# A change to a kernel

A Trainium2 kernel in Tile. Each change is traced through the code before it is run; then its result is given, and at the end why.

## The inputs

From the reference program:

~~~python
D_MODEL = 1024
BATCH = 1
SEQ = 256
DEPTH = 2
N_HEADS_MLA = 8
MLA_QK_NOPE = 64
MLA_QK_ROPE = 32
MLA_V = 64
MLA_Q_RANK = 768
MLA_KV_RANK = 256
MLA_QK = MLA_QK_NOPE + MLA_QK_ROPE
N_HEADS_SB = 8
SB_HEAD = 64
N_HEADS_MOBA = 8
MOBA_HEAD = 64
MOBA_BLOCK = 256
MOBA_TOPK = 3
MOBA_Q_CHUNK = 32
Q_BLOCK = 128
ROPE_THETA = 500000.0
PARTIAL_ROPE_DIM = MOBA_HEAD // 4
D_FF = 4 * D_MODEL
N_BRANCH = 3
EPS = 1e-6
NEG_INF = -1e30
W_MLA = N_HEADS_MLA * MLA_V
W_SB = N_HEADS_SB * SB_HEAD
W_MOBA = N_HEADS_MOBA * MOBA_HEAD
IN_SPLITS = (MLA_Q_RANK, MLA_KV_RANK, MLA_QK_ROPE, 3 * W_SB, 3 * W_MOBA, N_BRANCH * D_MODEL)
D_IN = sum(IN_SPLITS)
SPLIT_POINTS = [int(v) for v in np.cumsum(IN_SPLITS)[:-1]]
HEAD_DIM = 64
FOX_HEADS = 4
NSA_HEADS = 8
NSA_KV_GROUPS = 2
DIL_HEADS = 4
MIX_WIDTH = (FOX_HEADS + NSA_HEADS + DIL_HEADS) * HEAD_DIM
DIL_PATTERNS = ((128, 1), (512, 4), (2048, 16))
ROPE_DIM = HEAD_DIM // 4
CMP_BLOCK = 32
CMP_STRIDE = 16
CMP_HIDDEN = 4 * HEAD_DIM
def setup_inputs(seed=0):
    out = dict(first_inputs(seed))
    for name, value in second_inputs(seed + 1).items():
        if name != "x":
            out[name + "_2"] = value
    return out
def setup_inputs(seed=0):
    import zlib
    import numpy as np
    out = dict(_drawn_inputs(seed))
    spreads = {}
    factors = {'norm1_g': 4.941,
     'norm2_g': 2.817,
     'q_norm_g': 8.0,
     'kv_norm_g': 8.0,
     'b_nsa_gate_2': 22.605,
     'cmp_pos_k_2': 8.0,
     'conv_b_2': 5.143}
    for name, (base, spread) in spreads.items():
        noise = np.random.default_rng([zlib.crc32(name.encode()), seed]).standard_normal(out[name].shape)
        drawn = base * np.exp(spread * noise) if base else spread * noise
        out[name] = __import__('jax').numpy.asarray(drawn.astype(out[name].dtype))
    for name, factor in factors.items():
        out[name] = (out[name] * factor).astype(out[name].dtype)
    return out
~~~

## The kernel

This version passes the check below.

~~~python
import math
import numpy as np
import concourse.bass as bass
import concourse.tile as tile
from concourse import mybir
F32 = mybir.dt.float32
I32 = mybir.dt.int32
R = mybir.dt.float32r
AF = mybir.ActivationFunctionType
OP = mybir.AluOpType
AX = mybir.AxisListType.X
P = 128
S = 256
D = 1024
EPS = 1e-6
BIG = 1e30
THETA = 500000.0
FFC = 22
def shape_consts():
    p = np.arange(P)[:, None]
    f = np.arange(P)[None, :]
    out = {}
    out["ident"] = (p == f).astype(np.float32)
    diag = np.where(f > p, BIG, 0.0)
    out["cmask"] = np.concatenate([diag, np.zeros((P, P)), diag], 1)
    def count(q, k):
        d = q - k
        ok = d >= 0
        return (ok & (d <= 128)).astype(int) + (ok & (d % 4 == 0) & (d <= 512)) + (ok & (d % 16 == 0) & (d <= 2048))
    def dil(q, k):
        n = count(q, k)
        return np.where(n > 0, -np.log(np.maximum(n, 1)), BIG)
    k2 = np.arange(S)[None, :]
    out["dmask"] = np.concatenate([dil(p, f), dil(p + P, k2)], 1)
    strict = np.where(f <= p, -BIG, 0.0)
    out["zmask"] = np.concatenate([strict, np.zeros((P, P)), strict], 1)
    out["tri"] = (p >= f).astype(np.float32)
    out["upper"] = np.concatenate([(p <= f), np.ones((P, P))], 1)
    out["quad"] = np.repeat((p % 32 == 0).astype(np.float32), P, 1)
    n = np.arange(16)[None, :]
    bad = [np.where((16 * n + 31 <= p + t * P) & (n < 15), 0.0, BIG) for t in range(2)]
    out["nmask"] = np.concatenate(bad, 1)
    out["nvalid"] = np.concatenate([(b == 0).astype(np.float32) for b in bad], 1)
    out["hblk"] = (p // 16 == np.arange(8)[None, :]).astype(np.float32)
    inv32 = THETA ** (-np.arange(0, 32, 2) / 32.0)
    inv16 = THETA ** (-np.arange(0, 16, 2) / 16.0)
    first, second = np.concatenate([inv32, inv16] * 2), np.concatenate([inv16] * 2)
    out["inv"] = np.repeat(np.concatenate([first, second])[None, :], P, 0)
    off = np.concatenate([[0.0] * 24, [0.5] * 24] * 2 + [[0.0] * 8, [0.5] * 8] * 2)
    out["half"] = np.repeat(off[None, :], P, 0)
    return {k: np.ascontiguousarray(v, np.float32) for k, v in out.items()}
CONST_AT = {}
_at = 0
for _k, _v in shape_consts().items():
    CONST_AT[_k] = (_at, _v.shape[1])
    _at += _v.shape[1]
CONST_W = _at
def const_array():
    return np.ascontiguousarray(np.concatenate(list(shape_consts().values()), 1), np.float32)
class Net:
    def __init__(self, tc, ctx, T, out):
        self.tc, self.nc, self.T, self.out = tc, tc.nc, T, out
        pool = lambda **k: ctx.enter_context(tc.tile_pool(**k))
        self.cp = pool(name="cp", bufs=1)
        self.wp = pool(name="wp", bufs=3)
        self.sp = pool(name="sp", bufs=2)
        self.bp = None
        self.phase = "init"
        self.nw = 4
        self.mods, self.todo = {}, []
        self.pp = pool(name="pp", bufs=4, space=bass.MemoryType.PSUM)
        self.n = 0
    def nm(self, s):
        self.n += 1
        return f"{s}.{self.phase}_{self.n}"
    def t(self, tag, shape, dt=F32, bufs=2):
        return self.sp.tile(list(shape), dt, name=self.nm(tag), tag=tag, bufs=bufs)
    def b(self, tag, shape, dt=F32, bufs=1):
        return self.bp.tile(list(shape), dt, name=self.nm(tag), tag=tag, bufs=bufs)
    def g2(self, shape=(P, 512), dt=F32):
        return self.sp.tile(list(shape), dt, name=self.nm("g2"), tag="g2", bufs=8)
    def at(self):
        return self.pp.tile([P, 512], F32, name=self.nm("at"), tag="at", bufs=4)
    def acc(self):
        return self.pp.tile([P, 512], F32, name=self.nm("acc"), tag="acc", bufs=4)
    def act(self, out, in_, func=AF.Copy, **k):
        return self.nc.scalar.activation(out, in_, func, **k)
    def tt(self, out, a, b, op):
        return self.nc.vector.tensor_tensor(out, a, b, op=op)
    def ts(self, out, a, s1, op0, s2=None, op1=None):
        if op1 is None:
            return self.nc.vector.tensor_scalar(out, a, s1, None, op0=op0)
        return self.nc.vector.tensor_scalar(out, a, s1, s2, op0=op0, op1=op1)
    def stt(self, out, a, s, b, op0, op1):
        return self.nc.vector.scalar_tensor_tensor(out, a, s, b, op0=op0, op1=op1)
    def mm(self, out, l, r, start, stop):
        self.nc.tensor.matmul(out, l, r, start=start, stop=stop)
    def split(self, H, L, src):
        self.act(H, src)
        self.tt(L, src, H.bitcast(F32), OP.subtract)
    def wload(self, parts, kc, n):
        raw = self.wp.tile([P, kc, n], F32, name=self.nm("wr"), tag="wr", bufs=3)
        for sl, ap in parts:
            self.nc.sync.dma_start(raw[sl], ap)
        return raw
    def granule(self, raw):
        shape = [P] + list(raw.shape[1:])
        H = self.wp.tile(shape, R, name=self.nm("wh"), tag="wh", bufs=self.nw)
        L = self.wp.tile(shape, R, name=self.nm("wl"), tag="wl", bufs=self.nw)
        self.split(H, L, raw)
        return H, L
    def wsplit(self, raw, kc, n):
        out = []
        step = max(1, 1024 // n)
        for a in range(0, kc, step):
            m = min(step, kc - a)
            H, L = self.granule(raw[:, a:a + m, :])
            out += [(H[:, i, :], L[:, i, :]) for i in range(m)]
        return out
    def piece(self, W, k0, kc, c0, n):
        src = W[k0 * P:(k0 + kc) * P, c0:c0 + n].rearrange("(k p) c -> p k c", p=P)
        return self.wload([(slice(0, P), src)], kc, n)
    def weights(self, W, k0, kc, c0, n):
        return self.wsplit(self.piece(W, k0, kc, c0, n), kc, n)
    def mm3_rows(self, out, x, xk, w, wk, n, t, first, last, c0=0):
        xs = slice(t * P, (t + 1) * P)
        (xh, xl), (wh, wl) = x, w[wk]
        self.mm(out, xh[:, xk, xs], wh[:, c0:c0 + n], first, False)
        self.mm(out, xh[:, xk, xs], wl[:, c0:c0 + n], False, False)
        self.mm(out, xl[:, xk, xs], wh[:, c0:c0 + n], False, last)
    def mm3_cols(self, out, x, xk, w, wk, first, last):
        (xh, xl), (wh, wl) = x, w
        self.mm(out, wh[:, wk, :], xh[:, xk, :], first, False)
        self.mm(out, wh[:, wk, :], xl[:, xk, :], False, False)
        self.mm(out, wl[:, wk, :], xh[:, xk, :], False, last)
    def rows_product(self, x, x0, K, W, c0, n, evac):
        step = 4 if n > 256 else 8
        ps = [self.acc() for _ in range(2)]
        for k0 in range(0, K, step):
            kc = min(step, K - k0)
            w = self.weights(W, k0, kc, c0, n)
            for t in range(2):
                for k in range(kc):
                    self.mm3_rows(ps[t][:, :n], x, x0 + k0 + k, w, k, n, t, k0 + k == 0, k0 + k == K - 1)
        for t in range(2):
            evac(t, ps[t][:, :n])
    def cols_product(self, x, K, W, c0, psum=None):
        raw = self.piece(W, 0, K, c0, 256)
        ps = (psum or self.acc)()
        for m in range(2):
            w = self.granule(raw[:, :, m * P:(m + 1) * P])
            for k in range(K):
                self.mm3_cols(ps[:, m * S:(m + 1) * S], x, k, w, k, k == 0, k == K - 1)
        return ps
    def out_product(self, acc, x, xk, w, first, last):
        for k in range(len(w)):
            for t in range(2):
                for h in range(2):
                    self.mm3_rows(acc[t][h], x, xk + k, w, k, 512, t, first and k == 0, last and k == len(w) - 1, h * 512)
    def new_acc(self):
        return [[self.acc() for _ in range(2)] for _ in range(2)]
    def setup(self):
        nc, cp = self.nc, self.cp
        nc.scalar.preload_act_table_set("natural_log_exp_and_others")
        cst = cp.tile([P, CONST_W], F32, name="cst", tag="cst")
        nc.scalar.dma_start(cst, self.T["consts"])
        self.c = {k: cst[:, a:a + w] for k, (a, w) in CONST_AT.items()}
        self.ident = self.c["ident"]
        self.eps = cp.tile([P, 1], F32, name="eps", tag="eps")
        nc.vector.memset(self.eps, EPS)
        self.one = cp.tile([P, 1], F32, name="one", tag="one")
        nc.vector.memset(self.one, 1.0)
        self.x = []
        for t in range(2):
            xt = cp.tile([P, D], F32, name=f"x{t}", tag=f"x{t}")
            nc.scalar.dma_start(xt, self.T["x"][0, t * P:(t + 1) * P, :])
            self.x.append(xt)
    def columns(self):
        T, nc = self.T, self.nc
        self.col = {}
        for tag, names in (("col0", ("norm1_g", "norm2_g", "b_ada")),
                           ("col1", ("q_norm_g", "kv_norm_g", "attn_pre_norm_2", "ffn_pre_norm_2"))):
            st = self.g2((P, P))
            at, spans = 0, []
            for n in names:
                m = T[n].shape[0] * T[n].shape[1] // P
                nc.gpsimd.dma_start(st[at:at + m, :], T[n].rearrange("l (k p) -> (l k) p", p=P))
                spans.append((n, at, m))
                at += m
            ps = self.at()
            nc.tensor.transpose(ps[:, 0:at], st[0:at, :], self.ident[0:at, 0:at])
            col = self.cp.tile([P, at], F32, name=tag, tag=tag)
            nc.vector.tensor_copy(col, ps[:, 0:at])
            for n, a, m in spans:
                self.col[n] = [col[:, a + l * m // 2:a + (l + 1) * m // 2] for l in range(2)]
    def rope_tables(self):
        nc, cp = self.nc, self.cp
        N = 128
        ang = self.g2((P, N))
        inv = self.c["inv"]
        for at, n, i0, pos in ((0, 48, 0, "positions"), (96, 16, 48, "positions_2")):
            pi = self.t("posi", [P, 2], I32, 2)
            for t in range(2):
                nc.gpsimd.dma_start(pi[:, t:t + 1], self.T[pos][0, t * P:(t + 1) * P])
            pf = self.t("posf", [P, 2], F32, 2)
            nc.vector.tensor_copy(pf, pi)
            for t in range(2):
                self.ts(ang[:, at + t * n:at + (t + 1) * n], inv[:, i0:i0 + n], pf[:, t:t + 1], OP.mult)
        off = self.c["half"]
        k = self.g2((P, N))
        r = self.g2((P, N))
        q = self.g2((P, N))
        magic = 1.5 * 2.0 ** 23
        c1 = 3.140625
        c2 = round((math.pi - c1) * 2.0 ** 22) / 2.0 ** 22
        c3 = math.pi - c1 - c2
        def rnd(x):
            self.ts(x, x, magic, OP.add)
            self.ts(x, x, -magic, OP.add)
        self.stt(k, ang, 1.0 / math.pi, off, OP.mult, OP.add)
        rnd(k)
        self.stt(r, k, -c1, ang, OP.mult, OP.add)
        self.stt(r, k, -c2, r, OP.mult, OP.add)
        self.stt(r, k, -c3, r, OP.mult, OP.add)
        self.stt(r, off, math.pi, r, OP.mult, OP.add)
        self.ts(q, k, 0.5, OP.mult)
        rnd(q)
        self.stt(k, q, -2.0, k, OP.mult, OP.add)
        self.tt(k, k, k, OP.mult)
        self.ts(k, k, -2.0, OP.mult, 1.0, OP.add)
        self.tt(k, k, r, OP.mult)
        self.tt(r, r, r, OP.mult)
        f = math.factorial
        self.ts(q, r, -1.0 / f(11), OP.mult)
        for c in (1.0 / f(9), -1.0 / f(7), 1.0 / f(5), -1.0 / f(3)):
            self.stt(q, q, c, r, OP.add, OP.mult)
        self.stt(q, q, 1.0, k, OP.add, OP.mult)
        tabs = []
        for name, at, step, s0, c0, half in (("rt0", 0, 48, 0, 24, 16), ("rt1", 0, 48, 16, 40, 8), ("rt2", 96, 16, 0, 8, 8)):
            CS = cp.tile([P, 2, half], F32, name=name + "c", tag=name + "c")
            SN = cp.tile([P, 2, 2, half], F32, name=name + "s", tag=name + "s")
            v = q[:, at:at + 2 * step].rearrange("p (t n) -> p t n", t=2)
            nc.vector.tensor_copy(CS, v[:, :, c0:c0 + half])
            nc.vector.tensor_copy(SN[:, :, 1, :], v[:, :, s0:s0 + half])
            self.ts(SN[:, :, 0, :], v[:, :, s0:s0 + half], -1.0, OP.mult)
            tabs.append((CS, SN, half))
        self.rope_mla, self.rope_mb, self.rope_2 = tabs
    def rope(self, x1, x2, g, tab, t):
        CS, SN, half = tab
        cos = CS[:, t, None, :].to_broadcast([P, g, half])
        nsn = SN[:, t, None, 0, :].to_broadcast([P, g, half])
        sn = SN[:, t, None, 1, :].to_broadcast([P, g, half])
        a = self.t("ropea", [P, g, half], F32, 1)
        b = self.t("ropeb", [P, g, half], F32, 1)
        self.tt(a, x2, nsn, OP.mult)
        self.tt(b, x1, sn, OP.mult)
        self.tt(x1, x1, cos, OP.mult)
        self.tt(x2, x2, cos, OP.mult)
        self.tt(x1, x1, a, OP.add)
        self.tt(x2, x2, b, OP.add)
    def bcast(self, src, n, tag="mod", bufs=2):
        b = (self.b if tag == "bcs" else self.t)(tag, [P, n], F32, bufs)
        self.nc.gpsimd.dma_start(b, src[None, :].to_broadcast([P, n]))
        return b
    def rstd(self, parts, width, junk):
        ss = self.t("ss", [P, 8], F32, 4)
        for i, (a, j) in enumerate(zip(parts, junk)):
            self.act(j, a, AF.Square, accum_out=ss[:, i:i + 1])
        if len(parts) == 2:
            self.tt(ss[:, 0:1], ss[:, 0:1], ss[:, 1:2], OP.add)
        self.act(ss[:, 2:3], ss[:, 0:1], AF.Ln, scale=1.0 / width, bias=self.eps)
        self.ts(ss[:, 4:5], ss[:, 0:1], 1.0 / width, OP.mult, EPS, OP.add)
        self.act(ss[:, 3:4], ss[:, 2:3], AF.Exp, scale=-0.5)
        r = ss[:, 3:4]
        self.stt(ss[:, 5:6], r, ss[:, 4:5], r, OP.mult, OP.mult)
        self.ts(ss[:, 5:6], ss[:, 5:6], -0.5, OP.mult, 1.5, OP.add)
        self.tt(ss[:, 6:7], ss[:, 5:6], r, OP.mult)
        return ss[:, 6:7]
    def to_hT(self, H, L, src, t, gain, shift=None):
        n = src.shape[1] // P
        for a in range(0, n, 4):
            b = min(n, a + 4)
            ps = self.at()
            h = self.g2((P, 4, P))
            for i in range(a, b):
                self.nc.tensor.transpose(ps[:, (i - a) * P:(i - a + 1) * P], src[:, i * P:(i + 1) * P], self.ident)
            for i in range(a, b):
                o, p = h[:, i - a, :], ps[:, (i - a) * P:(i - a + 1) * P]
                g = gain[:, i:i + 1]
                if i % 2:
                    if shift is None:
                        self.act(o, p, AF.Copy, scale=g)
                    else:
                        self.act(o, p, AF.Identity, scale=g, bias=shift[:, i:i + 1])
                elif shift is None:
                    self.ts(o, p, g, OP.mult)
                else:
                    self.ts(o, p, g, OP.mult, shift[:, i:i + 1], OP.add)
            sl = (slice(None), slice(a, b), slice(t * P, (t + 1) * P))
            self.split(H[sl], L[sl], h[:, 0:b - a, :])
    def norm_hT(self, gain, shift=None):
        H = self.t("hTh", [P, 8, S], R, 1)
        L = self.t("hTl", [P, 8, S], R, 1)
        for t in range(2):
            xn = self.t("xn", [P, D], F32, 2)
            r = self.rstd([self.x[t]], D, [xn])
            self.ts(xn, self.x[t], r, OP.mult)
            self.to_hT(H, L, xn, t, gain, shift)
        return H, L
    def softmax_heads(self, qT, kT, mask, rscale=None, guard=False):
        ps = self.at()
        self.mm(ps[:, 0:P], qT[:, 0:P], kT[:, 0:P], True, True)
        self.mm(ps[:, P:3 * P], qT[:, P:S], kT, True, True)
        s = self.t("s", [P, 3 * P], F32, 3)
        st = self.t("st", [P, 8], F32, 4)
        sl = (slice(0, P), slice(P, 3 * P))
        for i in range(2):
            self.nc.vector.tensor_tensor_reduce(out=s[:, sl[i]], in0=ps[:, sl[i]], in1=mask[:, sl[i]], scale=1.0,
                                                scalar=3.0e38, op0=OP.add, op1=OP.min, accum_out=st[:, i:i + 1])
        for i in range(2):
            self.act(s[:, sl[i]], s[:, sl[i]], AF.Exp, scale=-1.0, bias=st[:, i:i + 1], accum_out=st[:, 2 + i:3 + i])
        if guard:
            self.ts(st[:, 2:4], st[:, 2:4], 1e-30, OP.max)
        self.nc.vector.reciprocal(st[:, 4:6], st[:, 2:4])
        if rscale is not None:
            self.tt(st[:, 4:6], st[:, 4:6], rscale, OP.mult)
        for i in range(2):
            self.ts(s[:, sl[i]], s[:, sl[i]], st[:, 4 + i:5 + i], OP.mult)
        pt = self.at()
        for i in range(3):
            self.nc.tensor.transpose(pt[:, i * P:(i + 1) * P], s[:, i * P:(i + 1) * P], self.ident)
        pT = self.t("pT", [P, 3 * P], F32, 2)
        self.act(pT, pt[:, :3 * P])
        return pT
    def av(self, out, v, pT, first, last):
        self.mm(out, v(0), pT[:, 0:S], first, False)
        self.mm(out[:, P:S], v(1), pT[:, S:3 * P], False, last)
    def attend(self, heads, oT, chunk):
        H, L = oT
        ps = self.at()
        for j, branches in enumerate(heads):
            o = ps[64 * j:64 * j + 64, 0:S]
            for i, (qT, kT, mask, v, rs, guard) in enumerate(branches):
                pT = self.softmax_heads(qT, kT, mask, rs, guard)
                self.av(o, v, pT, i == 0, i == len(branches) - 1)
        self.split(H[:, chunk, :], L[:, chunk, :], ps[:, 0:S])
    def new_oT(self, n=4):
        return self.b("oTh", [P, n, S], R, 2), self.b("oTl", [P, n, S], R, 2)
    def transpose_rows(self, dst, src, t, scale=None):
        n = len(dst)
        for a in range(0, n, 4):
            b = min(n, a + 4)
            ps = self.acc()
            for i in range(a, b):
                self.nc.tensor.transpose(ps[:, (i - a) * P:(i - a + 1) * P], src[:, i * P:(i + 1) * P], self.ident)
            for i in range(a, b):
                self.act(dst[i][:, t * P:(t + 1) * P], ps[:, (i - a) * P:(i - a + 1) * P], scale=1.0 if scale is None else scale)
    def c_act(self):
        nc = self.nc
        c8 = self.g2((8, P))
        nc.scalar.dma_start(c8, self.T["c"].rearrange("o (k p) -> (o k) p", p=P))
        e = self.g2((8, P))
        self.act(e, c8, AF.Exp, scale=-1.0)
        self.ts(e, e, 1.0, OP.add)
        nc.vector.reciprocal(e, e)
        self.tt(c8, c8, e, OP.mult)
        ps = self.at()
        nc.tensor.transpose(ps[:, 0:8], c8, self.ident[0:8, 0:8])
        crep = self.cp.tile([P, 8, 32], F32, name="crep", tag="crep")
        nc.vector.memset(crep, 0.0)
        nc.vector.tensor_copy(crep[:, :, 0], ps[:, 0:8])
        self.crep = crep
    def want(self, l, j, rows=False, gain=None):
        T, cell = self.T, {}
        def half(h, psum):
            if not cell:
                cell["o"] = self.bcast(T["b_ada"][l, j * D:(j + 1) * D], D) if rows else self.t("modc", [P, 8], F32, 8)
                self.mods[l, j] = cell["o"]
            out = cell["o"]
            c0 = j * D + h * 512
            ps = psum()
            for k0 in (0, 4):
                raw = self.piece(T["w_ada"][l], k0, 4, c0, 512)
                for g in range(4):
                    self.mm(ps[32 * g:32 * g + 32, :], self.crep[:, k0 + g, :], raw[:, g, :], k0 == 0, k0 == 4)
            part = self.g2()
            self.act(part, ps)
            o = psum()
            if rows:
                self.mm(o, self.c["quad"], part, True, True)
                sl = slice(h * 512, (h + 1) * 512)
                self.tt(out[:, sl], out[:, sl], o, OP.add)
                return
            for i in range(4):
                self.mm(o[:, i:i + 1], part[:, i * P:(i + 1) * P], self.c["quad"][:, 0:1], True, True)
            at, sl = 8 * j + 4 * h, slice(4 * h, 4 * h + 4)
            self.tt(out[:, sl], o[:, 0:4], self.col["b_ada"][l][:, at:at + 4], OP.add)
            if gain is not None:
                self.stt(out[:, sl], out[:, sl], 1.0, self.col[gain][l][:, sl], OP.add, OP.mult)
        self.todo += [lambda p: half(0, p), lambda p: half(1, p)]
    def residual_gate(self, t, acc, gate):
        for h in range(2):
            sl = slice(h * 512, (h + 1) * 512)
            tmp = self.g2()
            self.tt(tmp, acc[h], gate[:, sl], OP.mult)
            self.tt(self.x[t][:, sl], self.x[t][:, sl], tmp, OP.add)
    def stick_head(self, qT, kT, v, out):
        c = self.c
        ps = self.at()
        self.mm(ps[:, 0:S], kT[:, 0:P], qT, True, True)
        self.mm(ps[:, S:3 * P], kT[:, P:S], qT[:, P:S], True, True)
        zm = self.t("s", [P, 3 * P], F32, 3)
        self.tt(zm, ps[:, :3 * P], c["zmask"], OP.add)
        e = self.g2((P, 3 * P))
        self.act(e, zm, AF.Abs)
        self.act(e, e, AF.Exp, scale=-1.0)
        self.act(e, e, AF.Ln, bias=self.one)
        self.stt(e, zm, 0.0, e, OP.max, OP.add)
        rp = self.at()
        self.mm(rp[:, 0:S], c["tri"], e[:, 0:S], True, False)
        self.mm(rp[:, P:S], c["upper"][:, P:S], e[:, S:3 * P], False, True)
        self.mm(rp[:, S:3 * P], c["tri"], e[:, S:3 * P], True, True)
        self.tt(zm, zm, rp[:, :3 * P], OP.subtract)
        aT = self.t("pT", [P, 3 * P], F32, 2)
        self.act(aT, zm, AF.Exp)
        self.av(out, v, aT, True, True)
    def branch_merge(self, l, hT, gc, oT, W, merged, first, psum, on_pair=None):
        for i in range(4):
            z = self.cols_product(hT, 8, self.T["w_in"][l], gc + i * 256, psum)
            e = self.g2()
            self.sigmoid(e, z)
            o = self.cols_product(oT, 4, W, i * 256, psum)
            dst = merged[:, 2 * i:2 * i + 2, :].rearrange("p a b -> p (a b)")
            if first:
                self.tt(dst, o, e, OP.mult)
            else:
                self.tt(e, o, e, OP.mult)
                self.tt(dst, dst, e, OP.add)
            if on_pair is not None:
                on_pair(i, dst)
    def sigmoid(self, e, z):
        self.act(e, z, AF.Exp, scale=-1.0)
        self.ts(e, e, 1e18, OP.min)
        self.act(e, e, AF.Ln, bias=self.one[0:e.shape[0]])
        self.act(e, e, AF.Exp, scale=-1.0)
    def fill(self, n=1, psum=None):
        for _ in range(n):
            if self.todo:
                ph, self.phase = self.phase, "ada"
                self.todo.pop(0)(psum or self.acc)
                self.phase = ph
    def block1_layer(self, l, bp):
        nc, T = self.nc, self.T
        self.bp = bp
        W = T["w_in"][l]
        B1, A1 = self.mods[l, 0], self.mods[l, 1]
        self.phase = "n1"
        hT = self.norm_hT(A1, B1)
        vt = lambda: self.b("v", [P, 2, 512], F32, 3)
        self.want(l, 2, True)
        self.want(l, 3)
        self.want(l, 4, gain="norm2_g")
        if l == 0:
            self.want(1, 0)
            self.want(1, 1, gain="norm1_g")
        self.phase = "lap"
        lat = [self.b("lat", [P, 1056], F32, 2) for _ in range(2)]
        for i in range(3):
            self.rows_product(hT, 0, 8, W, i * 352, 352,
                              lambda t, ps, i=i: self.act(lat[t][:, i * 352:(i + 1) * 352], ps))
        lh = self.b("qkT", [P, 8, S], R, 4)
        ll = self.b("qkT", [P, 8, S], R, 4)
        gq = self.b("gq", [P, 8], F32, 2)
        nc.vector.tensor_copy(gq[:, 0:6], self.col["q_norm_g"][l])
        nc.vector.tensor_copy(gq[:, 6:8], self.col["kv_norm_g"][l])
        for t in range(2):
            xn = self.t("xn", [P, D], F32, 2)
            r = self.rstd([lat[t][:, 0:768]], 768, [xn[:, 0:768]])
            r2 = self.rstd([lat[t][:, 768:1024]], 256, [xn[:, 768:1024]])
            self.ts(xn[:, 0:768], lat[t][:, 0:768], r, OP.mult)
            self.ts(xn[:, 768:1024], lat[t][:, 768:1024], r2, OP.mult)
            self.to_hT(lh, ll, xn, t, gq)
            self.rope(lat[t][:, None, 1024:1040], lat[t][:, None, 1040:1056], 1, self.rope_mla, t)
        latT = (lh, ll)
        self.phase = "sbp"
        v_sb = vt()
        self.rows_product(hT, 0, 8, W, 2080, 512, lambda t, ps: self.act(v_sb[:, t, :], ps))
        self.fill()
        qk = self.b("qkT", [P, 8, S], F32, 4)
        for i in range(4):
            ps = self.cols_product(hT, 8, W, 1056 + i * 256)
            self.act(qk[:, 2 * i:2 * i + 2, :].rearrange("p a b -> p (a b)"), ps, scale=0.125 if i < 2 else 1.0)
        self.fill()
        self.phase = "lap"
        qT = self.b("qkT", [P, 8, S], F32, 4)
        kT = self.b("qkT", [P, 8, S], F32, 4)
        v_la = vt()
        for part in range(2):
            def evac(t, ps, part=part):
                row = self.g2()
                self.act(row[:, 0:384], ps)
                rv = row[:, 0:384].rearrange("p (g d) -> p g d", d=96)
                self.rope(rv[:, :, 64:80], rv[:, :, 80:96], 4, self.rope_mla, t)
                pt = self.acc()
                for i in range(4):
                    nc.tensor.transpose(pt[0:96, i * P:(i + 1) * P], rv[:, i, :], self.ident)
                self.act(qT[0:96, 4 * part:4 * part + 4, t * P:(t + 1) * P],
                         pt[0:96, :].rearrange("p (k c) -> p k c", c=P), scale=-1.0 / math.sqrt(96.0))
            self.rows_product(latT, 0, 6, T["w_uq"][l], 384 * part, 384, evac)
        for part in range(2):
            def evac(t, ps, part=part):
                row = self.g2()
                pv = ps.rearrange("p (g d) -> p g d", d=P)
                rv = row[:, 0:384].rearrange("p (g d) -> p g d", d=96)
                self.act(rv[:, :, 0:64], pv[:, :, 0:64])
                nc.vector.tensor_copy(rv[:, :, 64:96], lat[t][:, None, 1024:1056].to_broadcast([P, 4, 32]))
                self.act(v_la[:, t, 256 * part:256 * part + 256].rearrange("p (g d) -> p g d", d=64), pv[:, :, 64:128])
                pt = self.acc()
                for i in range(4):
                    nc.tensor.transpose(pt[0:96, i * P:(i + 1) * P], rv[:, i, :], self.ident)
                self.act(kT[0:96, 4 * part:4 * part + 4, t * P:(t + 1) * P],
                         pt[0:96, :].rearrange("p (k c) -> p k c", c=P))
            self.rows_product(latT, 6, 2, T["w_ukv"][l], 512 * part, 512, evac)
        self.phase = "sba"
        o_sb = self.new_oT()
        for i in range(4):
            ps = self.at()
            for j in range(2):
                h, r = 2 * i + j, slice(64 * j, 64 * j + 64)
                self.stick_head(qk[r, i, :], qk[r, 4 + i, :], lambda t, h=h: v_sb[:, t, h * 64:h * 64 + 64], ps[r, 0:S])
            self.split(o_sb[0][:, i, :], o_sb[1][:, i, :], ps[:, 0:S])
        self.phase = "mbp"
        v_mb = vt()
        self.rows_product(hT, 0, 8, W, 3616, 512, lambda t, ps: self.act(v_mb[:, t, :], ps))
        self.fill()
        qkm = self.b("qkT", [P, 8, S], F32, 4)
        for part in range(2):
            def evac(t, ps, part=part):
                row = self.g2()
                self.act(row, ps)
                rv = row.rearrange("p (g d) -> p g d", d=64)
                self.rope(rv[:, :, 0:8], rv[:, :, 8:16], 8, self.rope_mb, t)
                self.transpose_rows([qkm[:, 4 * part + i, :] for i in range(4)], row, t, -0.125 if part == 0 else None)
            self.rows_product(hT, 0, 8, W, 2592 + 512 * part, 512, evac)
            self.fill()
        cm = self.c["cmask"]
        self.phase = "laa"
        o_la = self.new_oT()
        for i in range(4):
            self.attend([[(qT[0:96, 2 * i + j, :], kT[0:96, 2 * i + j, :], cm,
                           lambda t, h=2 * i + j: v_la[:, t, h * 64:h * 64 + 64], None, False)] for j in range(2)], o_la, i)
        self.phase = "mg1"
        merged = self.b("merged", [P, 8, S], F32, 1)
        self.branch_merge(l, hT, 5152, o_sb, T["w_o_sb"][l], merged, True, self.acc)
        self.fill(2)
        self.phase = "mba"
        o_mb = self.new_oT()
        for i in range(4):
            self.attend([[(qkm[64 * j:64 * j + 64, i, :], qkm[64 * j:64 * j + 64, 4 + i, :], cm,
                           lambda t, h=2 * i + j: v_mb[:, t, h * 64:h * 64 + 64], None, False)] for j in range(2)], o_mb, i)
        self.phase = "mg2"
        self.branch_merge(l, hT, 4128, o_la, T["w_o_mla"][l], merged, False, self.acc)
        self.fill(20)
        self.phase = "wout"
        gate1 = self.mods[l, 2]
        acc = self.new_acc()
        def out_pair(i, dst):
            mh = self.g2((P, 2, S), R)
            ml = self.g2((P, 2, S), R)
            self.split(mh.rearrange("p a b -> p (a b)"), ml.rearrange("p a b -> p (a b)"), dst)
            self.out_product(acc, (mh, ml), 0, self.weights(T["w_out"][l], 2 * i, 2, 0, D), i == 0, i == 3)
        self.branch_merge(l, hT, 6176, o_mb, T["w_o_moba"][l], merged, False, self.at, out_pair)
        for t in range(2):
            self.residual_gate(t, acc[t], gate1)
    def block1_ffn(self, l):
        T = self.T
        self.want(l, 5, True)
        self.phase = "n2"
        hT = self.norm_hT(self.mods[l, 4], self.mods[l, 3])
        self.phase = "ff"
        acc = self.new_acc()
        for i in range(16):
            z = self.cols_product(hT, 8, T["w_ff1"][l], i * 256, self.at)
            u = self.g2()
            self.act(u, z, AF.Relu)
            self.tt(u, u, u, OP.mult)
            fh = self.g2((P, 2, S), R)
            fl = self.g2((P, 2, S), R)
            self.split(fh.rearrange("p a b -> p (a b)"), fl.rearrange("p a b -> p (a b)"), u)
            self.out_product(acc, (fh, fl), 0, self.weights(T["w_ff2"][l], 2 * i, 2, 0, D), i == 0, i == 15)
            if i in (4, 8):
                self.fill(1, self.at)
        for t in range(2):
            self.residual_gate(t, acc[t], self.mods[l, 5])
    def final_norm(self):
        g = self.bcast(self.T["final_norm_g"], D)
        for t in range(2):
            junk = self.t("xn", [P, D], F32, 2)
            r = self.rstd([self.x[t]], D, [junk])
            self.stt(self.x[t], self.x[t], r, g, OP.mult, OP.mult)
    def post_norm(self, acc, g):
        for t in range(2):
            junk = self.t("xn", [P, D], F32, 2)
            r = self.rstd(acc[t], D, [junk[:, 0:512], junk[:, 512:1024]])
            for h in range(2):
                sl = slice(h * 512, (h + 1) * 512)
                tmp = self.g2()
                self.stt(tmp, acc[t][h], r, g[:, sl], OP.mult, OP.mult)
                self.tt(self.x[t][:, sl], self.x[t][:, sl], tmp, OP.add)
    def compress(self, l, kv, row, pos, w1, win_out):
        nc = self.nc
        ps = self.at()
        for g in range(2):
            for t in range(2):
                nc.tensor.transpose(ps[:, g * S + t * P:g * S + (t + 1) * P], row[t][:, g * P:(g + 1) * P], self.ident)
        k2 = self.b("k2T", [P, 2, S], F32, 1)
        pv = ps.rearrange("p (g c) -> p g c", g=2)
        nc.vector.tensor_copy(k2[0:64], pv[0:64])
        nc.vector.tensor_copy(k2[64:128, :, 0:S - 1], pv[64:128, :, 1:S])
        nc.vector.memset(k2[64:128, :, S - 1:S], 0.0)
        posr = self.b("posr", [16, P], F32, 1)
        nc.gpsimd.dma_start(posr, pos.rearrange("(j a) d -> j (a d)", a=2))
        pp = self.at()
        nc.tensor.transpose(pp[:, 0:16], posr, self.ident[0:16, 0:16])
        posT = self.b("posT", [P, 16], F32, 1)
        nc.vector.tensor_copy(posT, pp[:, 0:16])
        win = self.b("win", [P, 16, 32], F32, 1)
        nc.vector.memset(win, 0.0)
        for g in range(2):
            src = k2[:, g, 0:240].rearrange("p (n j) -> p j n", j=16)
            for j0, src in ((0, k2[:, g, 0:240]), (8, k2[:, g, 16:256])):
                sv = src.rearrange("p (n j a) -> p j n a", j=8, a=2)[:, :, :, 0]
                self.tt(win[:, j0:j0 + 8, g * 16:g * 16 + 15], sv,
                        posT[:, j0:j0 + 8, None].to_broadcast([P, 8, 15]), OP.add)
        wh = self.b("winh", [P, 16, 32], R, 1)
        wl = self.b("winl", [P, 16, 32], R, 1)
        self.split(wh, wl, win)
        hp = self.at()
        for u in range(2):
            w = self.weights(w1, 8 * u, 8, 0, 256)
            for k in range(8):
                j = 8 * u + k
                self.mm(hp[0:32, 0:256], wh[:, j, :], w[k][0], j == 0, False)
                self.mm(hp[0:32, 0:256], wh[:, j, :], w[k][1], False, False)
                self.mm(hp[0:32, 0:256], wl[:, j, :], w[k][0], False, j == 15)
        nc.vector.tensor_copy(win_out, hp[0:32, 0:256])
    def nsa_compressed(self, l, rows_k, rows_v):
        nc, T = self.nc, self.T
        hid = self.b("hid", [64, 256], F32, 1)
        self.compress(l, "k", rows_k, T["cmp_pos_k_2"][l], T["cmp_w1_k_2"][l], hid[0:32])
        self.compress(l, "v", rows_v, T["cmp_pos_v_2"][l], T["cmp_w1_v_2"][l], hid[32:64])
        u = self.b("gu", [64, 256], F32, 1)
        self.tt(u, hid, hid, OP.mult)
        self.ts(u, u, 0.044715, OP.mult, 1.0, OP.add)
        self.tt(u, u, hid, OP.mult)
        self.ts(u, u, 2.0 * math.sqrt(2.0 / math.pi), OP.mult)
        self.sigmoid(u, u)
        self.tt(hid, hid, u, OP.mult)
        ps = self.at()
        for c in range(2):
            nc.tensor.transpose(ps[:, c * 64:c * 64 + 64], hid[:, c * P:(c + 1) * P], self.ident[0:64, 0:64])
        hT = self.b("hidT", [P, 2, 64], F32, 1)
        nc.vector.tensor_copy(hT, ps[:, 0:P].rearrange("p (c n) -> p c n", c=2))
        hV = self.b("hidV", [P, 2, P], F32, 1)
        for c in range(2):
            nc.vector.tensor_copy(hV[:, c, :].rearrange("p (i m) -> p i m", i=4),
                                  hT[:, c, None, 32:64].to_broadcast([P, 4, 32]))
        w2 = self.b("w2", [P, 2, 2, 64], F32, 1)
        nc.gpsimd.dma_start(w2[:, 0], T["cmp_w2_k_2"][l].rearrange("(c p) d -> p c d", p=P))
        nc.gpsimd.dma_start(w2[:, 1], T["cmp_w2_v_2"][l].rearrange("(c p) d -> p c d", p=P))
        kc = self.b("kcb", [P, 32], F32, 1)
        nc.vector.memset(kc, 0.0)
        kp = self.at()
        for g in range(2):
            o = kp[64 * g:64 * g + 64, 0:16]
            for c in range(2):
                self.mm(o, w2[:, 0, c, :], hT[:, c, 16 * g:16 * g + 16], c == 0, c == 1)
            nc.vector.tensor_copy(kc[64 * g:64 * g + 64, 16 * g:16 * g + 16], o)
        vp = self.at()
        for c in range(2):
            self.mm(vp[:, 0:64], hV[:, c, :], w2[:, 1, c, :], c == 0, c == 1)
        vb = self.b("vcb", [P, 8, 64], F32, 1)
        self.tt(vb, vp[:, None, 0:64].to_broadcast([P, 8, 64]), self.c["hblk"][:, :, None].to_broadcast([P, 8, 64]), OP.mult)
        return kc, vb
    def block2_layer(self, l):
        nc, T = self.nc, self.T
        W = T["w_in_2"][l]
        self.phase = "n3"
        hT = self.norm_hT(self.col["attn_pre_norm_2"][l])
        c = self.c
        tab = self.rope_2
        self.phase = "nsp"
        nq = self.b("qkT", [P, 8, S], F32, self.nqk)
        v_n = self.b("v", [P, 2, 512], F32, 2)
        v_d = self.b("v", [P, 2, 512], F32, 2)
        gates = self.b("gates", [P, 2, 24], F32, 1)
        kcr, vcr = [None, None], [None, None]
        def evac_q(t, ps):
            row = self.g2()
            self.act(row.rearrange("p (i g d) -> p g i d", i=4, g=2), ps.rearrange("p (g i d) -> p g i d", g=2, i=4))
            rv = row.rearrange("p (g d) -> p g d", d=64)
            self.rope(rv[:, :, 0:8], rv[:, :, 8:16], 8, tab, t)
            self.transpose_rows([nq[:, i, :] for i in range(4)], row, t, -0.125)
        def evac_kv(t, ps):
            kr = self.b("kcr", [P, 2, 2, 64], F32, 2)
            vr = self.b("vcr", [P, 2, 2, 64], F32, 2)
            row = self.g2()
            self.act(row[:, 0:512], ps)
            rv = row.rearrange("p (g d) -> p g d", d=64)
            for a in (0, 4):
                self.rope(rv[:, a:a + 2, 0:8], rv[:, a:a + 2, 8:16], 2, tab, t)
            pv = rv[:, 0:2, None, :].to_broadcast([P, 2, 2, 64])
            nc.vector.tensor_copy(kr, pv)
            nc.vector.tensor_copy(vr, rv[:, 2:4, None, :].to_broadcast([P, 2, 2, 64]))
            kcr[t], vcr[t] = kr.rearrange("p a b d -> p (a b d)"), vr.rearrange("p a b d -> p (a b d)")
            self.transpose_rows([nq[:, 4, :]], row[:, 256:384], t)
            nc.vector.tensor_copy(v_n[:, t, 0:128], row[:, 384:512])
        bg = self.bcast(T["b_nsa_gate_2"][l], 24, "bcs", 2)
        def evac_w(t, ps):
            row = self.g2()
            self.act(row[:, 0:280], ps)
            rv = row[:, 0:128].rearrange("p (g d) -> p g d", d=64)
            self.rope(rv[:, :, 0:8], rv[:, :, 8:16], 2, tab, t)
            self.transpose_rows([nq[:, 5, :]], row[:, 0:128], t)
            nc.vector.tensor_copy(v_n[:, t, 128:256], row[:, 128:256])
            gt = gates[:, t, :]
            self.tt(gt, row[:, 256:280], bg, OP.add)
            self.act(gt, gt, AF.Exp, scale=-1.0)
            self.ts(gt, gt, 1.0, OP.add)
            nc.vector.reciprocal(gt, gt)
        self.rows_product(hT, 0, 8, W, 772, 512, evac_q)
        self.rows_product(hT, 0, 8, W, 1284, 512, evac_kv)
        self.rows_product(hT, 0, 8, W, 1796, 280, evac_w)
        self.phase = "nsc"
        mix = self.b("mixh", [P, 8, S], R, 1), self.b("mixl", [P, 8, S], R, 1)
        kc, vb = self.nsa_compressed(l, kcr, vcr)
        sp = self.at()
        for t in range(2):
            for i in range(4):
                self.mm(sp[:, t * P + i * 32:t * P + i * 32 + 32], nq[:, i, t * P:(t + 1) * P], kc, True, True)
        sc = self.b("sc", [P, 2, 8, 16], F32, 1)
        mk = c["nmask"].rearrange("p (t n) -> p t n", t=2)
        ok = c["nvalid"].rearrange("p (t n) -> p t n", t=2)
        st = self.b("scs", [P, 2, 8], F32, 2)
        rd = self.b("scr", [P, 2, 8], F32, 2)
        for t in range(2):
            s3 = sc[:, t]
            self.tt(s3, sp[:, t * P:(t + 1) * P].rearrange("p (h n) -> p h n", n=16),
                    mk[:, t, None, :].to_broadcast([P, 8, 16]), OP.add)
        nc.vector.tensor_reduce(st, sc, axis=AX, op=OP.min)
        self.tt(sc.rearrange("p t h n -> p (t h) n"), sc.rearrange("p t h n -> p (t h) n"),
                st.rearrange("p t h -> p (t h)")[:, :, None].to_broadcast([P, 16, 16]), OP.subtract)
        self.act(sc, sc, AF.Exp, scale=-1.0)
        for t in range(2):
            self.tt(sc[:, t], sc[:, t], ok[:, t, None, :].to_broadcast([P, 8, 16]), OP.mult)
        nc.vector.tensor_reduce(rd, sc, axis=AX, op=OP.add)
        self.ts(rd, rd, 1e-30, OP.max)
        nc.vector.reciprocal(rd, rd)
        gv = gates.rearrange("p t (g i b) -> p t i g b", g=2, i=4)
        for t in range(2):
            self.tt(rd[:, t].rearrange("p (i g) -> p i g", g=2), rd[:, t].rearrange("p (i g) -> p i g", g=2),
                    gv[:, t, :, :, 0], OP.mult)
        self.tt(sc.rearrange("p t h n -> p (t h) n"), sc.rearrange("p t h n -> p (t h) n"),
                rd.rearrange("p t h -> p (t h)")[:, :, None].to_broadcast([P, 16, 16]), OP.mult)
        pp = self.at()
        for t in range(2):
            nc.tensor.transpose(pp[:, t * P:(t + 1) * P], sc[:, t].rearrange("p h n -> p (h n)"), self.ident)
        pcT = self.b("pcT", [P, S], F32, 1)
        self.act(pcT, pp[:, 0:S])
        self.phase = "nsa"
        for i in range(4):
            ps = self.at()
            for j in range(2):
                o = ps[64 * j:64 * j + 64, 0:S]
                r = slice(64 * j, 64 * j + 64)
                h = 4 * j + i
                self.mm(o, vb[:, 2 * i + j, :], pcT, True, False)
                for b in range(2):
                    gs = gates.rearrange("p t (h b) -> p t h b", b=3)[:, :, h, 1 + b]
                    pT = self.softmax_heads(nq[r, i, :], nq[r, 4 + b, :], c["cmask"], gs, True)
                    self.av(o, lambda t: v_n[:, t, 128 * b + 64 * j:128 * b + 64 * j + 64], pT, False, b == 1)
            self.split(mix[0][:, 2 + i, :], mix[1][:, 2 + i, :], ps[:, 0:S])
        self.phase = "fxp"
        fqk = self.b("qkT", [P, 8, S], F32, self.nqk)
        for i in range(2):
            ps = self.cols_product(hT, 8, W, i * 256)
            self.act(fqk[:, 2 * i:2 * i + 2, :].rearrange("p a b -> p (a b)"), ps, scale=-0.125 if i == 0 else 1.0)
        bf = self.bcast(T["b_forget_2"][l], 4, "bcs", 2)
        lf = self.b("lf", [P, 2, 4], F32, 1)
        def evac_f(t, ps):
            self.act(v_n[:, t, 256:512], ps[:, 0:256])
            self.tt(lf[:, t, :], ps[:, 256:260], bf, OP.add)
        self.rows_product(hT, 0, 8, W, 512, 260, evac_f)
        lf2 = lf.rearrange("p t h -> p (t h)")
        la = self.b("lfa", [P, 8], F32, 1)
        self.act(la, lf2, AF.Abs)
        self.act(la, la, AF.Exp, scale=-1.0)
        self.act(la, la, AF.Ln, bias=self.one)
        self.stt(lf2, lf2, 0.0, la, OP.min, OP.subtract)
        def fox_mask(h):
            cp = self.at()
            self.mm(cp[:, 0:S], lf[:, 0, h:h + 1].to_broadcast([P, P]), c["upper"], True, False)
            self.mm(cp[:, P:S], lf[:, 1, h:h + 1].to_broadcast([P, P]), c["upper"][:, 0:P], False, True)
            m = self.g2((P, 3 * P))
            self.tt(m[:, 0:P], cp[:, 0:P], c["cmask"][:, 0:P], OP.add)
            self.tt(m[:, P:3 * P], cp[:, 0:S], c["cmask"][:, P:3 * P], OP.add)
            return m
        self.phase = "fxa"
        for i in range(2):
            heads = []
            for j in range(2):
                h, r = 2 * i + j, slice(64 * j, 64 * j + 64)
                heads.append([(fqk[r, i, :], fqk[r, 2 + i, :], fox_mask(h),
                               lambda t, h=h: v_n[:, t, 256 + h * 64:320 + h * 64], None, True)])
            self.attend(heads, mix, i)
        self.phase = "dip"
        def evac_d(t, ps):
            row = self.g2()
            self.act(row, ps)
            rv = row.rearrange("p (g d) -> p g d", d=64)
            self.rope(rv[:, :, 0:8], rv[:, :, 8:16], 8, tab, t)
            self.transpose_rows([fqk[:, 4 + i, :] for i in range(2)], row[:, 0:256], t, -0.125)
            self.transpose_rows([fqk[:, 6 + i, :] for i in range(2)], row[:, 256:512], t)
        self.rows_product(hT, 0, 8, W, 2076, 512, evac_d)
        self.rows_product(hT, 0, 8, W, 2588, 256, lambda t, ps: self.act(v_d[:, t, 0:256], ps))
        self.phase = "dia"
        for i in range(2):
            self.attend([[(fqk[64 * j:64 * j + 64, 4 + i, :], fqk[64 * j:64 * j + 64, 6 + i, :], c["dmask"],
                           lambda t, h=2 * i + j: v_d[:, t, h * 64:h * 64 + 64], None, True)] for j in range(2)], mix, 6 + i)
        self.phase = "wo2"
        pg = self.bcast(T["attn_post_norm_2"][l], D)
        acc = self.new_acc()
        Wo = T["w_out_2"][l]
        order = [2, 3, 4, 5, 0, 1, 6, 7]
        for n in range(0, 8, 2):
            a = order[n]
            if 2 <= a < 6:
                parts = [(slice(64 * j, 64 * j + 64),
                          Wo[256 + 256 * j + 64 * (a - 2):256 + 256 * j + 64 * a, :].rearrange("(k p) c -> p k c", p=64))
                         for j in range(2)]
                w = self.wsplit(self.wload(parts, 2, D), 2, D)
            else:
                w = self.weights(Wo, a, 2, 0, D)
            self.out_product(acc, mix, a, w, n == 0, n == 6)
        self.post_norm(acc, pg)
        self.phase = "cw"
        cw = self.b("cw", [P, 4, 44], F32, 1)
        for half in range(2):
            cr = self.b("cr", [88, P], F32, 1)
            if half == 0:
                nc.gpsimd.dma_start(cr, T["conv_w_2"][l, 0:2].rearrange("j (c p) -> (j c) p", p=P))
            else:
                nc.gpsimd.dma_start(cr[0:44], T["conv_w_2"][l, 2].rearrange("(c p) -> c p", p=P))
                nc.gpsimd.dma_start(cr[44:88], T["conv_b_2"][l].rearrange("(c p) -> c p", p=P))
            ps = self.at()
            nc.tensor.transpose(ps[:, 0:88], cr, self.ident[0:88, 0:88])
            nc.vector.tensor_copy(cw[:, 2 * half:2 * half + 2, :].rearrange("p a b -> p (a b)"), ps[:, 0:88])
        self.phase = "n4"
        hT = self.norm_hT(self.col["ffn_pre_norm_2"][l])
        pg = self.bcast(T["ffn_post_norm_2"][l], D)
        acc = self.new_acc()
        self.phase = "ff2"
        def conv(dst, ps, chunk):
            for m in range(2):
                d = dst[:, m * S:(m + 1) * S]
                u = ps[:, m * S:(m + 1) * S]
                ch = chunk + m
                self.act(d, u, AF.Identity, scale=cw[:, 2, ch:ch + 1], bias=cw[:, 3, ch:ch + 1])
                self.stt(d[:, 1:S], u[:, 0:S - 1], cw[:, 1, ch:ch + 1], d[:, 1:S], OP.mult, OP.add)
                self.stt(d[:, 2:S], u[:, 0:S - 2], cw[:, 0, ch:ch + 1], d[:, 2:S], OP.mult, OP.add)
        for i in range(11):
            ca = self.g2()
            cb = self.g2()
            conv(ca, self.cols_product(hT, 8, T["w_up_2"][l], i * 256, self.at), 2 * i)
            conv(cb, self.cols_product(hT, 8, T["w_up_2"][l], 2816 + i * 256, self.at), 22 + 2 * i)
            e = self.g2()
            self.sigmoid(e, ca)
            self.tt(ca, ca, cb, OP.mult)
            self.tt(ca, ca, e, OP.mult)
            fh = self.g2((P, 2, S), R)
            fl = self.g2((P, 2, S), R)
            self.split(fh.rearrange("p a b -> p (a b)"), fl.rearrange("p a b -> p (a b)"), ca)
            self.out_product(acc, (fh, fl), 0, self.weights(T["w_down_2"][l], 2 * i, 2, 0, D), i == 0, i == 10)
        self.post_norm(acc, pg)
    def store(self):
        for t in range(2):
            self.nc.sync.dma_start(self.out[0, t * P:(t + 1) * P, :], self.x[t])
def network(tc, T, out, layers1=(0, 1), final=True, layers2=(0, 1)):
    from contextlib import ExitStack
    with ExitStack() as ctx:
        n = Net(tc, ctx, T, out)
        n.setup()
        if layers1:
            n.c_act()
        n.rope_tables()
        n.columns()
        for l in layers1:
            if (l, 0) not in n.mods:
                n.want(l, 0)
                n.want(l, 1, gain="norm1_g")
                n.fill(4)
            with tc.tile_pool(name="b1", bufs=1) as bp:
                n.block1_layer(l, bp)
            n.block1_ffn(l)
        if final:
            n.final_norm()
        n.nqk = 2
        with tc.tile_pool(name="b2", bufs=1) as n.bp:
            for l in layers2:
                n.block2_layer(l)
        n.store()
_INS = ["x", "c", "positions", "w_ada", "b_ada", "norm1_g", "norm2_g", "w_in", "q_norm_g", "w_uq", "kv_norm_g",
        "w_ukv", "w_o_mla", "w_o_sb", "w_o_moba", "w_out", "w_ff1", "w_ff2", "final_norm_g", "positions_2",
        "attn_pre_norm_2", "attn_post_norm_2", "ffn_pre_norm_2", "ffn_post_norm_2", "w_in_2", "b_forget_2",
        "b_nsa_gate_2", "cmp_pos_k_2", "cmp_w1_k_2", "cmp_w2_k_2", "cmp_pos_v_2", "cmp_w1_v_2", "cmp_w2_v_2",
        "w_out_2", "w_up_2", "conv_w_2", "conv_b_2", "w_down_2"]
_OUT = (1, S, D)
def kernel(**inputs):
    import concourse.bacc as _bacc
    from concourse.bass_utils import run_bass_kernel_spmd as _run
    nc = _bacc.Bacc("TRN2", target_bir_lowering=False, num_devices=1)
    arrays, T = {}, {}
    for name in _INS:
        a = np.ascontiguousarray(inputs[name])
        arrays[f"in_{name}_dram"] = a
        T[name] = nc.dram_tensor(f"in_{name}_dram", a.shape, mybir.dt.from_np(a.dtype), kind="ExternalInput").ap()
    a = const_array()
    arrays["in_consts_dram"] = a
    T["consts"] = nc.dram_tensor("in_consts_dram", a.shape, F32, kind="ExternalInput").ap()
    out = nc.dram_tensor("out_0_dram", _OUT, F32, kind="ExternalOutput").ap()
    with tile.TileContext(nc) as tc:
        network(tc, T, out)
    r = _run(nc, [arrays], core_ids=[0])
    return r.results[0]["out_0_dram"]
~~~

## The check

Each version is built for the chip and then run in the instruction-level simulator with its race detector on. The run must end, and the outputs must be finite and agree with the reference within bounds. A version can fail by a data race, a semaphore race, a deadlock, NaN or inf, wrong values, a read of memory that it has not written, or a refusal by the build. The simulator fills memory that was never written with NaN and refuses most reads of bytes that still belong to an earlier tile. Tile gives a tile its slot at its first write; tiles of one tag take their slots in the order in which the code first writes them, while other ready work may be reordered; a deadlock over slots is found when the kernel is built. The race detector takes semaphore waits and drains, with what follows from them, as order. Queue order serves between TensorE's matmuls and transposes, except in the row-tile case below; on another engine it does not order a compute instruction's write after an earlier compute instruction's read, whatever the distance. It also counts as data races, when nothing orders them, two engines on one PSUM bank and 32-partition quadrant, reads included; two matmuls from different row tiles of one tiling mode into one bank and quadrant; and two Pool instructions in which different Q7 cores both read or both write the same 16 partitions, the cores being counted from each operand's start partition. A wait on an engine's compute instruction covers its earlier compute instructions. Most reads of SBUF or PSUM bytes last written under another tensor's name are refused, padding included.

## Change 1, to the kernel above

~~~diff
--- before.py
+++ after.py
@@ -78,7 +78,7 @@
     def b(self, tag, shape, dt=F32, bufs=1):
         return self.bp.tile(list(shape), dt, name=self.nm(tag), tag=tag, bufs=bufs)
     def g2(self, shape=(P, 512), dt=F32):
-        return self.sp.tile(list(shape), dt, name=self.nm("g2"), tag="g2", bufs=8)
+        return self.sp.tile(list(shape), dt, name=self.nm("g2"), tag="g2", bufs=7)
     def at(self):
         return self.pp.tile([P, 512], F32, name=self.nm("at"), tag="at", bufs=4)
     def acc(self):
@@ -411,7 +411,7 @@
         self.mm(ps[:, S:3 * P], kT[:, P:S], qT[:, P:S], True, True)
         zm = self.t("s", [P, 3 * P], F32, 3)
         self.tt(zm, ps[:, :3 * P], c["zmask"], OP.add)
-        e = self.g2((P, 3 * P))
+        e = self.t("fm", [P, 3 * P], F32, 2)
         self.act(e, zm, AF.Abs)
         self.act(e, e, AF.Exp, scale=-1.0)
         self.act(e, e, AF.Ln, bias=self.one)
@@ -801,7 +801,7 @@
             cp = self.at()
             self.mm(cp[:, 0:S], lf[:, 0, h:h + 1].to_broadcast([P, P]), c["upper"], True, False)
             self.mm(cp[:, P:S], lf[:, 1, h:h + 1].to_broadcast([P, P]), c["upper"][:, 0:P], False, True)
-            m = self.g2((P, 3 * P))
+            m = self.t("fm", [P, 3 * P], F32, 2)
             self.tt(m[:, 0:P], cp[:, 0:P], c["cmask"][:, 0:P], OP.add)
             self.tt(m[:, P:3 * P], cp[:, 0:S], c["cmask"][:, P:3 * P], OP.add)
             return m
~~~

### Trace

1. Hunks in order.
 - `g2`: `bufs=8` becomes `bufs=7`. Tag "g2" in pool sp, largest tile [128, 512] F32 = 2048 B per partition.
 - `stick_head`: `e` leaves tag g2 for tag "fm", [P, 384] F32 = 1536 B, 2 slots, pool sp.
 - `fox_mask`: `m` moves to the same "fm" tag, same shape. PSUM tags at and acc stay 4+4 banks.

2. Can seven g2 slots deadlock? In `rope_tables` there are four tiles: `ang`, `k`, `r`, `q`. In `block1_ffn`, trip 0 uses `u`, `fh`, `fl`, and trip 1 takes three more. The seventh tile and the eighth reuse `u` and `fh` of trip 0. The last reader of `u` is its `split`, and the last reader of `fh` is its `out_product`; both precede the later write in code order. In the ff2 loop `ca`, `cb`, `e`, `fh`, `fl` are five tiles a trip, and trip 0's `ca` is already consumed by its split before trip 1's `e`. In `out_pair`, `e`, `mh`, `ml` make three. No point holds more than five, so no cycle arises here.

3. Can two fm slots deadlock? In fxa, `heads.append([... fox_mask(h) ...])` runs for j=0 and j=1, so two masks are written before `attend` reads them. For i=1 the third mask needs the first one's slot, last read by `softmax_heads` inside `attend(heads, mix, 0)`, issued before it. In `stick_head` one `e` lives per head; head 2 reuses head 0's slot after head 0's three `rp` matmuls. Two slots are just enough.

4. New tile's writes: `self.act(e, zm, AF.Abs)` fills all 384 columns before any read. `m[:, 0:P]` and `m[:, P:3 * P]` cover all 384 columns. Engines and memories are the former ones (SBUF, F32), so no operand rule changes.

5. Space: g2 frees 2048 B, fm adds 2*1536 = 3072 B, a net +1024 B per partition. Does it fit while b1 is open? Slots are rounded to 32 B.
 - CONST_W: 128+384+384+384+128+256+128+32+32+8+64+128 = 2056 columns = 8224 B.
 - cp: 8224 + eps/one 64 + x0,x1 8192 + crep 1024 + col0 512 + col1 192 + rope tables 768 = 18976.
 - wp: wr 3*8192 = 24576 (`piece(W, 0, K, c0, 256)`, K=8); wh 4*4096 = 16384; wl 16384. Sum 57344.
 - sp before: g2 16384; posi and posf 128; ropea/ropeb 512; mod 2*4096 = 8192; ss 128; hTh and hTl 16384; xn 8192; s 4608; st 128; pT 3072; modc 256. Sum 57984.
 - b1: v 3*4096 = 12288; lat 2*4224 = 8448; qkT 4*8192 = 32768; gq 64; oTh and oTl 4*4096 = 16384; merged 8192. Sum 78144.
 - Total before: 18976+57344+57984+78144 = 212448.

6. The limit: the Trainium skill's SBUF page gives 224 KiB active less 16 KiB of descriptor scratch, about 208 KiB, = 212992 B. The former kernel leaves 544 B. The new total is 212448+1024 = 213472, which is 480 B over.

7. Does rounding decide this? Without the 32 B rounding, eps and one save 56 B, posi and posf save 96 B: 213472-152 = 213320, still 328 B over. Could any counted tag be absent while b1 is open? sp is entered in `Net.__init__` and stays for the whole kernel, and its tags mod, xn, hTh, s, pT, modc and fm are all used in block 1 itself; posi and posf are used in sp before it. b1's tags are all used in `block1_layer`. Nothing drops out.

8. Block 2 for comparison: qkT falls to 2*8192, v to 2*4096, mixh/mixl 16384, and the small tags come to about 24 KB, so b2 is roughly 65 KB, well under b1's 78144. The overflow belongs to b1 alone.

9. Ordering: the slot waits for "fm" come from the tile framework as for any tag. PSUM use is unchanged, so no new bank pair appears.

10. Weighing: slot counts close with no cycle, and the new tiles are fully written before being read. The byte sum exceeds the usable partition by 480 B on every schedule, and it is met when the build lays out the pools, before anything runs. The forecast is a refusal for lack of SBUF space. The remaining doubt is that the limit is stated only as about 208 KiB.

Verdict before the run: the build refuses it (chance of passing: 7 in 100).

### Result

The version was refused by the build.

~~~text
ValueError: Not enough space for pool "b1" with 76.3125 kb per partition, max_allocated=0 in MemoryType.SB. There was 75.6875 kb per partition left
  Pool allocated at kernel.py:902
  line 932, in kernel: network(tc, T, out)
  line 890, in network: with ExitStack() as ctx:
~~~

## Trying a fix

Steps 5 and 6 found it: "b1" asks 76.3125 kb (78144 B), and 75.6875 kb (77504 B) is left. The build's shortage is 640 B, not 480 B. Dropping one 1536 B slot of tag "s" covers it; both users of that tag finish each tile before the next.

~~~diff
--- before.py
+++ after.py
@@ -312,5 +312,5 @@
         self.mm(ps[:, 0:P], qT[:, 0:P], kT[:, 0:P], True, True)
         self.mm(ps[:, P:3 * P], qT[:, P:S], kT, True, True)
-        s = self.t("s", [P, 3 * P], F32, 3)
+        s = self.t("s", [P, 3 * P], F32, 2)
         st = self.t("st", [P, 8], F32, 4)
         sl = (slice(0, P), slice(P, 3 * P))
@@ -410,5 +410,5 @@
         self.mm(ps[:, 0:S], kT[:, 0:P], qT, True, True)
         self.mm(ps[:, S:3 * P], kT[:, P:S], qT[:, P:S], True, True)
-        zm = self.t("s", [P, 3 * P], F32, 3)
+        zm = self.t("s", [P, 3 * P], F32, 2)
         self.tt(zm, ps[:, :3 * P], c["zmask"], OP.add)
         e = self.t("fm", [P, 3 * P], F32, 2)
~~~

The room left for "b1" becomes 77504 + 1536 = 79040 B, which is 896 B above its need, and "b2" needs only about 65 KB. The new risk is two slots for "s", but each tile's last use, a transpose or the Exp into `aT`, precedes the next tile's first write in code order. Seven g2 slots and two fm slots also close. A pass is likely; an unseen ordering fault is the remaining doubt. Chance of passing: 95 in 100.

The patched version passed the check.

The run confirms that the 1536 B released from tag "s" let the build through, and that two "s" slots, seven g2 slots and two fm slots finish together without a deadlock or race. The patch cures the fault for the check. It gives up the third "s" slot, so one tile fewer can overlap between heads; the change itself stays whole. The patched version was not run on a chip.

## Why change 1 failed

The deciding rule comes from the message: a pool must fit in what the open pools leave. One g2 slot fewer releases 2048 B and two fm slots take 3072 B, a net growth of 1024 B. Without it 78528 B would have been left, and b1 fitted with 384 B to spare. That margin alone protected these lines before the change.

On a chip. The build refuses this version, so no program exists and nothing reaches a chip.

The trace in hindsight. Steps 5 and 6 decided it, with the right pool and the right b1 sum.

- Step 6, "480 B over", repeated in step 10 as "by 480 B on every schedule": the message gives 640 B.
- Step 6, "The former kernel leaves 544 B": 384 B.
- Step 7, "still 328 B over": taking off the same 152 B from 640 B leaves 488 B.
- Step 2, "The seventh tile and the eighth reuse `u` and `fh` of trip 0": with seven slots and three tiles a trip, the eighth and the ninth do.

The step 6 limit is the 208 KiB of the Trainium skill's SBUF page. Less the 135328 B counted for cp, wp and the changed sp, it would leave 77664 B. The message leaves 160 B less, and no printed line accounts for them. The patched version passed with seven g2 slots and two fm slots, which bears out the verdicts of steps 2 and 3 that these counts do not deadlock.

To carry over. When a change moves a tile from a shared tag to a tag of its own, add slots times largest tile for both tags and compare the net growth with what the tightest later pool leaves. A margin of a few hundred bytes needs a full byte sum of every open pool.
